# A change to a kernel

A Trainium2 kernel in Tile for eight cores. Each change is traced through the code before it is run; then its result is given, and at the end why.

## The inputs

From the reference program:

~~~python
D_MODEL = 1024
BATCH = 1
SEQ = 4096
DEPTH = 1
N_META = 16
RET_HEADS = 4
RET_WIDTH = D_MODEL // 2
RET_DV = RET_WIDTH // RET_HEADS
RET_DK = RET_DV // 2
RET_QK_WIDTH = RET_HEADS * RET_DK
CHUNK = 128
ROPE_BASE = 10000.0
POOL_WINDOWS = (2, 4, 8, 16)
POOL_GROUPS = len(POOL_WINDOWS)
POOL_WIDTH = D_MODEL // 2
POOL_CH = POOL_WIDTH // POOL_GROUPS
MIX_WIDTH = RET_WIDTH + POOL_WIDTH
IN_COLS = 2 * RET_QK_WIDTH + 2 * RET_WIDTH + POOL_WIDTH
N_GROUPS = 4
EXPERTS_PER_GROUP = 8
N_EXPERTS = N_GROUPS * EXPERTS_PER_GROUP
D_EXPERT = D_MODEL // 2
TOP_K = 2
MOE_BLOCK = 128
LN_EPS = 1e-5
GN_EPS = 1e-6
ALPHA = (2 * DEPTH) ** 0.25
BETA = (8 * DEPTH) ** -0.25
kernel_name = 'hybrid_retention_pool_hmoe'
_drawn_inputs = setup_float32
def setup_float32(seed: int = 0) -> dict:
    key = jax.random.key(0)
    ks = jax.random.split(key, 22)
    def nrm(k, shape, scale):
        return jax.random.normal(k, shape, jnp.float32) * scale
    return {
        'x': nrm(ks[0], (BATCH, SEQ, D_MODEL), 1.0),
        'meta_tokens': nrm(ks[1], (N_META, D_MODEL), 1.0),
        'ln_emb_g': 1.0 + nrm(ks[2], (D_MODEL,), 0.02),
        'ln_emb_b': nrm(ks[3], (D_MODEL,), 0.02),
        'w_in': nrm(ks[4], (DEPTH, D_MODEL, IN_COLS), D_MODEL ** -0.5),
        'pool_w': nrm(ks[5], (DEPTH, POOL_GROUPS, POOL_CH, POOL_CH), POOL_CH ** -0.5),
        'pool_b': nrm(ks[6], (DEPTH, POOL_GROUPS, POOL_CH), 0.01),
        'pool_scale': 1.0 + nrm(ks[7], (DEPTH, POOL_WIDTH), 0.02),
        'w_out': nrm(ks[8], (DEPTH, MIX_WIDTH, D_MODEL), BETA * MIX_WIDTH ** -0.5),
        'ln1_g': 1.0 + nrm(ks[9], (DEPTH, D_MODEL), 0.02),
        'ln1_b': nrm(ks[10], (DEPTH, D_MODEL), 0.02),
        'router_group_w': nrm(ks[11], (DEPTH, D_MODEL, N_GROUPS), D_MODEL ** -0.5),
        'router_group_b': nrm(ks[12], (DEPTH, N_GROUPS), 0.01),
        'router_expert_w': nrm(ks[13], (DEPTH, D_MODEL, N_EXPERTS), D_MODEL ** -0.5),
        'router_expert_b': nrm(ks[14], (DEPTH, N_EXPERTS), 0.01),
        'expert_w_gate': nrm(ks[15], (DEPTH, N_EXPERTS, D_MODEL, D_EXPERT), D_MODEL ** -0.5),
        'expert_w_up': nrm(ks[16], (DEPTH, N_EXPERTS, D_MODEL, D_EXPERT), D_MODEL ** -0.5),
        'expert_w_down': nrm(ks[17], (DEPTH, N_EXPERTS, D_EXPERT, D_MODEL), BETA * D_EXPERT ** -0.5),
        'ln2_g': 1.0 + nrm(ks[18], (DEPTH, D_MODEL), 0.02),
        'ln2_b': nrm(ks[19], (DEPTH, D_MODEL), 0.02),
    }
def setup_float32(seed=0):
    import zlib
    import numpy as np
    out = dict(_drawn_inputs(seed))
    spreads = {}
    factors = {'meta_tokens': 14.487,
     'pool_b': 7.91,
     'pool_scale': 5.467,
     'router_group_b': 19.037,
     'router_expert_b': 19.616,
     'ln2_g': 8.426,
     'ln2_b': 8.266,
     'ln_emb_b': 3.491}
    for name, (base, spread) in spreads.items():
        noise = np.random.default_rng([zlib.crc32(name.encode()), seed]).standard_normal(out[name].shape)
        drawn = base * np.exp(spread * noise) if base else spread * noise
        out[name] = __import__('jax').numpy.asarray(drawn.astype(out[name].dtype))
    for name, factor in factors.items():
        out[name] = (out[name] * factor).astype(out[name].dtype)
    return out
def setup_inputs():
    return {k: jnp.asarray(v).astype(jnp.bfloat16) for k, v in setup_float32(0).items()}
~~~

## The kernel

This version passes the check below. Parts that the changes do not touch are left out, as marked.

~~~python
import contextlib
import numpy as np
import ml_dtypes
import concourse.bass as bass
import concourse.tile as tile
from concourse import mybir
from concourse.libnrt import TRN2_NUM_CORES_PER_NODE as NODE, PhysicalAddress, get_dma_mask_from_physical, logical_to_physical_core_id
F32 = mybir.dt.float32
BF = mybir.dt.bfloat16
ALU = mybir.AluOpType
AF = mybir.ActivationFunctionType
AX = mybir.AxisListType
G8 = [list(range(8))]
P = 128
D = 1024
T = 4
NE = 32
PCW = 23 + 4 + 36 + 128 + 32 + 32 + 36 + 4
# ... lines 19 to 24 stand in the diff
NPBF = ml_dtypes.bfloat16
def input_shard_spec():
    return {}
def _consts():
    c = {}
    h = np.arange(4)
    gam = 1.0 - 2.0 ** (-5.0 - h)
    inv = 10000.0 ** (-np.arange(32, dtype=np.float64) / 32)
    pos = np.arange(4112, dtype=np.float64)
    ang = (pos[:, None] * inv[None, :].astype(np.float32).astype(np.float64))
    cos, sin = np.cos(ang), np.sin(ang)
    cosf = np.concatenate([cos, cos], 1)
    sinf = np.concatenate([-sin, sin], 1)
    i = (pos - 16) % 128
    dq = gam[None, :] ** i[:, None]
    dk = gam[None, :] ** (-i[:, None]) * 0.125
    dec = np.concatenate([dq, dk], 1)
    full = np.stack([cosf[:, None, :] * dec[:, :, None], sinf[:, None, :] * dec[:, :, None]], 1)
    full = full.reshape(4112, 2, 512)
    c["rope"] = full[16:].reshape(4096, 1024).astype(NPBF)
# ... lines 45 to 63 left out
    def rows(a):
        return np.broadcast_to(np.asarray(a, np.float64)[None, None, :], (8, 128, len(a)))
    mine = np.arange(8.0)[:, None] + 8.0 * np.arange(4)[None, :]
    c["percore"] = np.concatenate([
        wst.reshape(8, 128, 18), g128, em,
        np.broadcast_to(np.arange(8.0)[:, None, None], (8, 128, 1)),
        np.broadcast_to(mine[:, None, :], (8, 128, 4)),
        rows(np.arange(36.0)), rows(np.ones(128)), rows((np.arange(8.0)[:, None] * CAP + 1024.0 * np.arange(4)).reshape(-1)), rows(np.repeat(np.arange(8.0), 4) * (OVER - CAP) + 7.0 * CAP), rows(128.0 * np.arange(36)),
# ... lines 72 to 74 left out
    for g, w in enumerate((2, 4, 8, 16)):
# ... lines 76 to 98 left out
def load_early(k):
    nc, cp, sp = k.nc, k.cpool, k.nc.sync
    cs = _consts()
    k.dram = {n: nc.inline_tensor(v, name="c_" + n) for n, v in cs.items()}
    pid, x = k.pid, k.ins["x"]
    k.m128 = cp.tile([P, 6, 128], BF, name="m128")
    sp.dma_start(out=k.m128[:], in_=k.dram["m128"][:, :].rearrange("p (a b) -> p a b", a=6))
    k.causal, k.ident, k.tri, k.i128b, k.ones = (k.m128[:, i] for i in range(5))
    k.ptile = k.m128[:, 5, 0:64]
    k.xt = [k.big.tile([P, D], BF, name=f"x{t}", offset=(64 + 2 * t) * 1024) for t in range(T)]
    for t in range(2):
        sp.dma_start(out=k.xt[t][:], in_=x[0, bass.ds(pid * 512 + t * 128, 128), :])
    k.rows = k.apool.tile([16, 128], BF, name="rows")
    k.rows2 = k.apool.tile([8, 128], BF, name="rows2")
    sp.dma_start(out=k.rows[0:8], in_=k.ins["ln_emb_g"][:].rearrange("(k p) -> k p", p=128))
    sp.dma_start(out=k.rows[8:16], in_=k.ins["ln_emb_b"][:].rearrange("(k p) -> k p", p=128))
    k.percore = cp.tile([P, PCW], F32, name="percore")
    sp.dma_start(out=k.percore[:], in_=k.dram["percore"][bass.ds(pid * 128, 128), :])
# ... lines 117 to 127 stand in the diff
        sp.dma_start(out=k.xa[16 * half:16 * half + 16], in_=x[0, bass.ds(k.hbase, 16), :])
        sp.dma_start(out=k.xb[16 * half:16 * half + 16], in_=k.ins["meta_tokens"][:, :])
    k.rope_ext = k.big.tile([32, 2, 256], BF, name="rope_ext", offset=91 * 1024)
    sp.dma_start(out=k.rope_ext[:], in_=k.dram["rope_ext"][:, :].rearrange("p (a b) -> p a b", a=2))
    sp.dma_start(out=k.w_in[:, :, 1536:2048], in_=wi[:, :, 1536:2048])
    sp.dma_start(out=k.rows2[0:4], in_=k.ins["pool_b"][0])
    sp.dma_start(out=k.rows2[4:8], in_=k.ins["pool_scale"][0].rearrange("(k p) -> k p", p=128))
    k.band = k.apool.tile([P, 4, 3, 128], BF, name="band")
    sp.dma_start(out=k.band[:], in_=k.dram["band"][:, :].rearrange("p (a b c) -> p a b c", a=4, b=3))
    k.pool_w = k.apool.tile([P, 4, 128], BF, name="pool_w")
    sp.dma_start(out=k.pool_w[:], in_=k.ins["pool_w"][0].rearrange("g c d -> c g d"))
    sp.dma_start(out=k.w_in[:, :, 1024:1536], in_=wi[:, :, 1024:1536])
    k.w_out = k.apool.tile([P, 8, D], BF, name="w_out")
    sp.dma_start(out=k.w_out[:], in_=k.ins["w_out"][0].rearrange("(k p) c -> p k c", p=128))
    k.bc = {}
    for n in ("ln1_g", "ln1_b"):
        k.bc[n] = cp.tile([P, D], BF, name="bc_" + n)
        sp.dma_start(out=k.bc[n][:], in_=k.ins[n][0].partition_broadcast(128))
    k.rw = k.apool.tile([P, 8, 36], BF, name="rw")
    sp.dma_start(out=k.rw[:, :, 32:36], in_=k.ins["router_group_w"][0].rearrange("(k p) c -> p k c", p=128))
    sp.dma_start(out=k.rw[:, :, 0:32], in_=k.ins["router_expert_w"][0].rearrange("(k p) c -> p k c", p=128))
    k.rb = k.apool.tile([P, 36], BF, name="rb")
    sp.dma_start(out=k.rb[:, 32:36], in_=k.ins["router_group_b"][0].partition_broadcast(128))
    sp.dma_start(out=k.rb[:, 0:32], in_=k.ins["router_expert_b"][0].partition_broadcast(128))
    pc = k.percore
    k.me, k.mine, k.i36, k.onesf = pc[:, 22:23], pc[:, 23:27], pc[:, 27:63], pc[:, 63:191]
    k.own_base, k.own_over, k.i36x128, k.mhalf = pc[:, 191:223], pc[:, 223:255], pc[:, 255:291], pc[:, 291:295]
def load_expert(k, name, kb, kk):
    nc = k.nc
    t_ = k.big.tile([P, 4 * kk, 4096 // kk], BF, name=name, offset=kb * 1024)
    for g in range(4):
        nc.sync.dma_start(out=t_[:, g * kk:(g + 1) * kk], in_=k.ins[name][0, bass.ds(k.pid + 8 * g, 1)].rearrange("e (k p) c -> p (e k) c", p=128))
    return t_
def rstd(k, mv_mean, mv_var, n, w, eps, scale=1.0, name="rs"):
    nc = k.nc
    rs = k.small.tile([P, 2, w], F32, name=name)
    nc.gpsimd.tensor_scalar(rs[:n, 0], mv_var, scale * scale, eps * scale * scale, ALU.mult, ALU.add)
# ... lines 165 to 175 left out
def embed_norm(k, src, n):
# ... lines 177 to 179 left out
    xn = k.work.tile([P, D], BF, name="xn")
    nc.vector.tensor_scalar(xn[:n], src, rs[:n], nmr[:n], ALU.mult, ALU.add)
    return xn
def embed_T(k, xn, n, hT, off):
    nc = k.nc
    pt = k.ptr.tile([P, 8, 128], BF, name="tr")
    for j in range(8):
        nc.tensor.transpose(pt[:, j, :n], xn[:n, j * 128:(j + 1) * 128], k.ident[:n, :n])
    for j in range(8):
        if j % 2:
            nc.vector.tensor_scalar(hT[:, j, off:off + n], pt[:, j, :n], k.cols[:, j:j + 1], k.cols[:, 8 + j:9 + j], ALU.mult, ALU.add)
        else:
            nc.scalar.activation(hT[:, j, off:off + n], pt[:, j, :n], AF.Identity, bias=k.cols[:, 8 + j:9 + j], scale=k.cols[:, j:j + 1])
def proj(k, hT, off, n, a, b):
    nc = k.nc
    ps = k.pmm.tile([P, 512], F32, name="mm")
    for j in range(8):
        nc.tensor.matmul(ps[:n, :b - a], lhsT=hT[:, j, off:off + n], rhs=k.w_in[:, j, a:b], start=(j == 0), stop=(j == 7))
    return ps
def rope(k, ps, n, nh, tab, out, i):
    nc = k.nc
    w = nh * 64
    a, b = k.ra[i % 2], k.rb_[i % 2]
    nc.vector.tensor_tensor(a[:n, :w], ps[:n, :w], tab[:, 0, :], ALU.mult)
    pv = ps[:n, :w].rearrange("p (h s d) -> p h s d", s=2, d=32)
    bv = b[:n, :w].rearrange("p (h s d) -> p h s d", s=2, d=32)
    tv = tab[:, 1, :].rearrange("p (h s d) -> p h s d", s=2, d=32)
    for s in range(2):
        nc.vector.tensor_tensor(bv[:, :, s, :], pv[:, :, 1 - s, :], tv[:, :, s, :], ALU.mult)
    nc.gpsimd.tensor_tensor(out, a[:n, :w], b[:n, :w], ALU.add)
def kv_state(k, kt, vt, n):
    nc = k.nc
    kv = k.pmm.tile([P, 512], F32, name="mm")
# ... lines 213 to 216 left out
def phase_a(k):
    nc, ap, cp, pc = k.nc, k.apool, k.cpool, k.percore
    def early(name, shape, kb, dt=BF):
        return k.big.tile(shape, dt, name=name, offset=int(kb * 1024))
    qk = [early(f"qk{t}", [P, 512], 32 + t) for t in range(T)]
# ... lines 222 to 231 left out
    hT = ap.tile([P, 8, 512], BF, name="hT")
    mixT = ap.tile([P, 8, 512], BF, name="mixT")
    v = [ap.tile([P, 512], BF, name=f"v{t}") for t in range(T)]
    sg = [ap.tile([P, 512], BF, name=f"sg{t}") for t in range(T)]
    kvg = [ap.tile([P, 2, 128], F32, name=f"kvg{t}") for t in range(T)]
    qz = [ap.tile([P, 2, 2, 128], BF, name=f"qz{t}") for t in range(T)]
    sT = [ap.tile([P, 4, 128], BF, name=f"sT{t}") for t in range(T)]
    Rf = [ap.tile([P, 2, 128], F32, name=f"R{i}") for i in range(2)]
    Rb = [ap.tile([P, 2, 128], BF, name=f"Rb{t}") for t in range(T)]
    k.cols = ap.tile([P, 32], F32, name="cols")
    k.lg = cp.tile([P, T, 40], F32, name="lg")
    for t in range(T):
        nc.vector.memset(qz[t][:], 0.0)
    nc.vector.memset(k.lg[:, :, 36:40], -1.0e30)
    g128 = [pc[:, 18 + pr:19 + pr] for pr in range(2)]
    def cols(a, b):
        pt = k.ptr.tile([P, 8, 128], BF, name="tr")
# ... lines 249 to 255 stand in the diff
        kv = kv_state(k, qk[t][:, 256:512], v[t], P)
        for pr in range(2):
            nc.scalar.mul(kvg[t][:, pr], kv[:, pr * 128:pr * 128 + 128], g128[pr])
        if t:
            prev = kvg[0] if t == 1 else loc[t - 2]
            for pr in range(2):
                out = locb[:, pr] if t == T - 1 else loc[t - 1][:, pr]
                nc.vector.scalar_tensor_tensor(out, prev[:, pr], g128[pr], kvg[t][:, pr], ALU.mult, ALU.add)
    cols(0, 16)
    xn0 = embed_norm(k, k.xt[0][:], P)
    xn1 = embed_norm(k, k.xt[1][:], P)
    embed_T(k, xn0, P, hT, 0)
    embed_T(k, xn1, P, hT, 128)
    xn2 = embed_norm(k, k.xt[2][:], P)
    do_qk(0)
    embed_T(k, xn2, P, hT, 256)
    xn3 = embed_norm(k, k.xt[3][:], P)
    do_qk(1)
    embed_T(k, xn3, P, hT, 384)
# ... lines 275 to 287 left out
    rope(k, proj(k, hTe, 0, 32, 256, 512), 32, 4, k.rope_ext, ke[:], 0)
    do_kv(3)
    cc, every = k.cc, k.every_st
    inc = cc.remote_dma_broadcast_einops(every[:], locb[:], remote_sem=cc.sems[0], repeat="R p a b -> S p R a b")
    cc.wait_inc(cc.sems[0], inc, acquire=[every[:]])
    k.wg = load_expert(k, "expert_w_gate", 64, 8)
    nc.scalar.copy(ve[:], proj(k, hTe, 0, 32, 512, 1024)[:32])
    def qkT(t):
        pt = k.ptr.tile([P, 8, 128], BF, name="tr")
        for j in range(4):
            nc.tensor.transpose(pt[:, j], qk[t][:, j * 128:j * 128 + 128], k.ident)
# ... lines 299 to 301 left out
    def scores(t):
        sc = k.pmm.tile([P, 512], F32, name="mm")
        for pr in range(2):
            nc.tensor.matmul(sc[:, pr * 256:pr * 256 + 256], lhsT=kT[t][:, pr], rhs=qz[t][:, pr].rearrange("p a b -> p (a b)"), start=True, stop=True)
        nc.vector.tensor_tensor(sT[t][:], sc[:].rearrange("p (h i) -> p h i", h=4), k.causal.unsqueeze(1).broadcast_to([P, 4, 128]), ALU.mult)
    def do_u(t):
        nc.scalar.copy(u[t][:], proj(k, hT, t * 128, P, 1536, 2048)[:])
    def do_gate(t):
        nc.scalar.activation(sg[t][:], proj(k, hT, t * 128, P, 1024, 1536)[:], AF.Silu)
    def pool1(t):
        pp = k.pmm.tile([P, 512], F32, name="mm")
# ... lines 313 to 320 left out
    def pool2(t):
        p2 = k.pmm.tile([P, 512], F32, name="mm")
# ... lines 323 to 330 left out
    nc.scalar.copy(ue[:], proj(k, hTe, 0, 32, 1536, 2048)[:32])
# ... lines 332 to 341 left out
    nc.vector.tensor_scalar(k.cols[:, 28:32], k.cols[:, 28:32], 1.0 / ALPHA, None, ALU.mult)
    nc.vector.tensor_scalar(k.cols[:, 24:28], k.cols[:, 20:24], 1.0 / ALPHA, None, ALU.mult)
# ... lines 344 to 364 left out
    def ret_out(t):
        ro = k.pmm.tile([P, 512], F32, name="mm")
# ... lines 367 to 376 left out
    def group_norm(t, ro):
# ... lines 378 to 382 left out
        rs, nmr = rstd(k, mv[:, :, 0], mv[:, :, 1], P, 4, 1e-6, scale=ALPHA, name="grs")
# ... lines 384 to 389 left out
    def ret_T(t, rn):
        pt = k.ptr.tile([P, 8, 128], BF, name="tr")
        for h in range(4):
            nc.tensor.transpose(pt[:, h], rn[:, h * 128:h * 128 + 128], k.ident)
        nc.scalar.copy(mixT[:, 0:4, t * 128:t * 128 + 128], pt[:, 0:4])
    def out_proj(t):
        ts = slice(t * 128, t * 128 + 128)
        po = []
        for j in range(2):
            p_ = k.pmm.tile([P, 512], F32, name="mm")
            for i, kk in enumerate((4, 5, 6, 7, 0, 1, 2, 3)):
                nc.tensor.matmul(p_[:], lhsT=mixT[:, kk, ts], rhs=k.w_out[:, kk, j * 512:j * 512 + 512], start=(i == 0), stop=False)
            for kk in range(4):
                nc.tensor.matmul(p_[:, kk * 128:kk * 128 + 128], lhsT=hT[:, 4 * j + kk, ts], rhs=k.ident, start=False, stop=(kk == 3))
            po.append(p_)
        return po
    def ln1(t, po):
        h1 = cp.tile([P, D], BF, name=f"h1_{t}")
        k.h1.append(h1)
        layer_norm(k, po, h1, "ln1_g", "ln1_b", ALPHA)
        if t < T - 1:
            k.ag_h1(t)
    def logits(t):
        pt = k.ptr.tile([P, 8, 128], BF, name="tr")
        h1T = k.work.tile([P, 8, 128], BF, name="h1T")
        for j in range(8):
            nc.tensor.transpose(pt[:, j], k.h1[t][:, j * 128:j * 128 + 128], k.ident)
        nc.vector.tensor_copy(h1T[:, 0:4], pt[:, 0:4])
        nc.scalar.copy(h1T[:, 4:8], pt[:, 4:8])
        ps = k.pmm.tile([P, 512], F32, name="mm")
        for j in range(8):
            nc.tensor.matmul(ps[:, :36], lhsT=h1T[:, j], rhs=k.rw[:, j], start=(j == 0), stop=(j == 7))
        route_tile(k, t, ps)
# ... lines 423 to 426 left out
    for n in ("ln2_g", "ln2_b"):
        k.bc[n] = k.cpool.tile([P, D], BF, name="bc_" + n)
# ... lines 429 to 457 left out
def normalize(k, parts, out, g, b, rs, nmr):
    nc = k.nc
    xn = k.work.tile([P, D], BF, name="xn")
# ... lines 461 to 465 left out
def route_tile(k, t, ps):
    nc, lg = k.nc, k.lg
    nc.vector.tensor_tensor(lg[:, t, 0:36], ps[:, :36], k.rb[:], ALU.add)
# ... lines 469 to 473 left out
    nc.vector.tensor_scalar(off[:], k.i36[:, 0:4], gif[:], -1.0e30, ALU.not_equal, ALU.mult)
    msk = k.small.tile([P, 32], F32, name="emsk")
    nc.vector.tensor_tensor(msk[:].rearrange("p (g e) -> p g e", g=4), lg[:, t, 0:32].rearrange("p (g e) -> p g e", g=4), off[:].unsqueeze(2).broadcast_to([P, 4, 8]), ALU.add)
    nc.vector.max_with_indices(k.em[:, t], k.ei[:, t], msk[:])
    nc.vector.tensor_copy(k.pay[:, t], k.ei[:, t, 0:2])
def weights(k):
    nc, mp = k.nc, k.mpool
    d = mp.tile([P, T, 4], F32, name="gd")
    nc.vector.tensor_tensor(d[:], k.lg[:, :, 32:36], k.gm[:, :, 0:1].broadcast_to([P, T, 4]), ALU.subtract)
# ... lines 483 to 493 left out
    nc.vector.tensor_reduce(gs[:], th[:], AX.X, ALU.add)
    gp = mp.tile([P, T], F32, name="gp")
    nc.vector.reciprocal(gp[:], gs[:])
    k.w12 = mp.tile([P, T, 2], F32, name="w12")
    nc.vector.tensor_scalar(k.w12[:, :, 0], t2[:], 0.5, 0.5, ALU.mult, ALU.add)
    nc.vector.tensor_scalar(k.w12[:, :, 1], t2[:], -0.5, 0.5, ALU.mult, ALU.add)
    nc.vector.tensor_tensor(k.w12[:], k.w12[:], gp[:].unsqueeze(2).broadcast_to([P, T, 2]), ALU.mult)
def route(k):
    nc, mp = k.nc, k.mpool
    pt = k.ptr.tile([P, 8, 128], BF, name="tr")
    nc.tensor.transpose(pt[:8, 0], k.pay[:].rearrange("p a b -> p (a b)"), k.ident)
    payT = mp.tile([8, 128], BF, name="payT")
    nc.vector.tensor_copy(payT[:], pt[:8, 0])
    every = k.every_r
    cc = k.cc
    inc = cc.remote_dma_broadcast_einops(every[:], payT[:], remote_sem=cc.sems[1], repeat="R p f -> S p R f")
    cc.wait_inc(cc.sems[1], inc, acquire=[every[:]])
# ... lines 511 to 547 stand in the diff
    for c in range(8):
        nc.tensor.transpose(pt[:, c, 0:8], every[:, c], k.ident[:8, :8])
    E = mp.tile([P, 2, 32], BF, name="E")
    nc.vector.tensor_copy(E[:].rearrange("p v (c t) -> p c t v", c=8), pt[:, :, 0:8].rearrange("p c (t v) -> p c t v", v=2))
    MA = mp.tile([P, 5, 32], BF, name="MA")
    M2 = mp.tile([P, 4, 32], BF, name="M2")
    mine = k.mine.unsqueeze(2).broadcast_to([P, 4, 32])
    nc.vector.tensor_tensor(MA[:, 0:4], E[:, 0:1].broadcast_to([P, 4, 32]), mine, ALU.is_equal)
    nc.vector.tensor_tensor(M2[:], E[:, 1:2].broadcast_to([P, 4, 32]), mine, ALU.is_equal)
    nc.vector.tensor_tensor(MA[:, 0:4], MA[:, 0:4], M2[:], ALU.add)
    MAf = MA[:].rearrange("p a b -> p (a b)")
    ps = k.pmm.tile([P, 512], F32, name="mm")
    nc.tensor.matmul(ps[:, 256:384], lhsT=k.ones, rhs=MAf[:, 0:128], start=True, stop=True)
    nc.tensor.matmul(ps[:, 0:128], lhsT=k.tri, rhs=MAf[:, 0:128], start=True, stop=True)
    A2 = mp.tile([P, 2, 32], BF, name="A2")
    nc.vector.tensor_tensor(A2[:], MA[:, 0:2], MA[:, 2:4], ALU.add)
    nc.vector.tensor_tensor(MA[:, 4], A2[:, 0], A2[:, 1], ALU.add)
    nc.vector.tensor_tensor_scan(sinc[:, 1:129], k.onesf, ps[:, 256:384], 0.0, ALU.mult, ALU.add)
# ... lines 566 to 568 left out
    sl = mp.tile([P, 4, 32], F32, name="sl")
    nc.vector.tensor_tensor(sl[:], sinc[:, 0:128].rearrange("p (a b) -> p a b", a=4), ps[:, 0:128].rearrange("p (a b) -> p a b", a=4), ALU.add)
    nbi = mp.tile([P, 4], I32, name="nbi")
    nc.vector.tensor_scalar(nbi[:], n4[:], 1.0 / 128, 127.0 / 128 - 0.5 + 1.0 / 256, ALU.mult, ALU.add)
    nb = mp.tile([P, 5], F32, name="nb")
    nc.vector.memset(nb[:, 0:1], 0.0)
    nc.vector.tensor_tensor_scan(nb[:, 1:5], k.onesf[:, 0:4], nbi[:], 0.0, ALU.mult, ALU.add)
    adj = mp.tile([P, 4], F32, name="adj")
    nc.vector.scalar_tensor_tensor(adj[:], nb[:, 0:4], 128.0, ends[:, 0:4], ALU.mult, ALU.subtract)
    nc.vector.tensor_tensor(sl[:], sl[:], adj[:].unsqueeze(2).broadcast_to([P, 4, 32]), ALU.add)
    nc.vector.tensor_tensor(sl[:], sl[:], MA[:, 0:4], ALU.mult)
    s2 = mp.tile([P, 2, 32], F32, name="s2")
    nc.vector.tensor_tensor(s2[:], sl[:, 0:2], sl[:, 2:4], ALU.add)
    nc.vector.tensor_tensor(s2[:, 0], s2[:, 0], s2[:, 1], ALU.add)
    slot = mp.tile([P, 32], F32, name="slot")
    none = mp.tile([P, 32], F32, name="none")
    nc.vector.tensor_scalar(none[:], MA[:, 4], -128.0 * 64, 128.0 * 64, ALU.mult, ALU.add)
    nc.vector.tensor_tensor(slot[:], s2[:, 0], none[:], ALU.add)
    k.slo = mp.tile([P, 32], F32, name="slo")
    shi_i = mp.tile([P, 32], I32, name="shi_i")
    nc.vector.tensor_scalar(shi_i[:], slot[:], 1.0 / 128, -63.5 / 128, ALU.mult, ALU.add)
    nc.vector.scalar_tensor_tensor(k.slo[:], shi_i[:], -128.0, slot[:], ALU.mult, ALU.add)
# ... lines 591 to 596 stand in the diff
    nc.vector.tensor_scalar(eg[:], k.i36, nb[:, 1:2], None, ALU.is_ge)
    for g in (2, 3):
        nc.vector.scalar_tensor_tensor(eg[:], k.i36, nb[:, g:g + 1], eg[:], ALU.is_ge, ALU.add)
    k.egi = mp.tile([P, 40], I32, name="egi")
    nc.vector.tensor_copy(k.egi[:, 0:36], eg[:])
    nc.vector.tensor_copy(k.egi[:, 36:37], nb[:, 4:5])
    pr = k.pmm.tile([P, 512], F32, name="mm")
    nc.tensor.matmul(pr[:, 0:32], lhsT=k.tri, rhs=MA[:, 4], start=True, stop=True)
    rr = mp.tile([P, 32], F32, name="rr")
    r1 = mp.tile([P, 32], F32, name="rr1")
    nc.vector.tensor_scalar(r1[:], pr[:, 0:32], float(CAP), None, ALU.is_ge)
    nc.vector.tensor_tensor(rr[:], pr[:, 0:32], k.own_base, ALU.add)
    nc.vector.tensor_tensor(r1[:], r1[:], k.own_over, ALU.mult)
    nc.vector.tensor_tensor(rr[:], rr[:], r1[:], ALU.add)
    rri = mp.tile([P, 32], I32, name="rri")
    nc.vector.tensor_scalar(rri[:], rr[:], 1.0, None, ALU.add)
    rhl = mp.tile([P, 2, 32], I32, name="rhl")
    nc.vector.tensor_scalar(rhl[:, 0], rri[:], 5, None, ALU.arith_shift_right)
    nc.vector.tensor_scalar(rhl[:, 1], rri[:], 31, None, ALU.bitwise_and)
    k.V = mp.tile([P, 2, 32], BF, name="V")
    nc.vector.tensor_copy(k.V[:], rhl[:])
def max_count(k):
    nc, mp = k.nc, k.mpool
    i8 = k.i36[:, 0:8]
    pt = k.ptr.tile([P, 8, 128], BF, name="tr")
    for c in range(8):
        nc.tensor.transpose(pt[:, c, 0:8], k.every_r[:, c], k.ident[:8, :8])
    ei = mp.tile([P, 64], I32, name="mc_i")
    nc.vector.tensor_copy(ei[:].rearrange("p (c w) -> p c w", c=8), pt[:, :, 0:8])
    nc.vector.tensor_scalar(ei[:], ei[:], 7, None, ALU.bitwise_and)
    ef = mp.tile([P, 64], BF, name="mc_f")
    nc.vector.tensor_copy(ef[:], ei[:])
    oa = mp.tile([P, 8, 64], BF, name="oa")
    nc.vector.tensor_tensor(oa[:], ef[:].unsqueeze(1).broadcast_to([P, 8, 64]), i8.unsqueeze(2).broadcast_to([P, 8, 64]), ALU.is_equal)
    pc_ = k.pmm.tile([P, 512], F32, name="mm")
    nc.tensor.matmul(pc_[:], lhsT=k.ones, rhs=oa[:].rearrange("p a b -> p (a b)"), start=True, stop=True)
    cnt = mp.tile([P, 256], F32, name="cnt")
    nc.vector.tensor_reduce(cnt[:], pc_[:].rearrange("p (a b) -> p a b", b=2), AX.X, ALU.add)
    mx = mp.tile([P, 1], F32, name="mxc")
    nc.vector.tensor_reduce(mx[:], cnt[:], AX.X, ALU.max)
    k.mci = mp.tile([P, 1], I32, name="mci")
    nc.vector.tensor_copy(k.mci[:], mx[:])
def list_of(k, oh, lo, vals, name):
# ... lines 640 to 646 stand in the diff
        nc.tensor.matmul(psv, lhsT=lo[:, i], rhs=rhs[:, :, i], start=(i == 0), stop=(i == 31))
    return step, psv
def lists(k, b0):
    nc, mp = k.nc, k.mpool
# ... lines 651 to 666 stand in the diff
        step(i)
# ... lines 668 to 683 stand in the diff
            nc.tensor.transpose(pt[:, j], xg[:, j * 128:j * 128 + 128], k.ident)
        xT = wk.tile([P, 8, 128], BF, name="xT")
        nc.vector.tensor_copy(xT[:], pt[:])
        return xT
    def half(xT, w, eg):
        ps = k.pmm.tile([P, 512], F32, name="mm")
        for j in range(8):
            nc.tensor.matmul(ps[:], lhsT=xT[:, j], rhs=w[:, bass.ds(eg * 8 + j, 1)], start=(j == 0), stop=(j == 7))
        return ps
    def aT_of(a):
        pt = k.ptr.tile([P, 8, 128], BF, name="tr")
        for j in range(4):
            nc.tensor.transpose(pt[:, j], a[:, j * 128:j * 128 + 128], k.ident)
        aT = wk.tile([P, 4, 128], BF, name="aT")
        nc.vector.tensor_copy(aT[:], pt[:, 0:4])
        return aT
    def down(aT, b, eg):
        y = wk.tile([P, D], BF, name="y", bufs=3)
        for h in range(2):
            py = k.pmm.tile([P, 512], F32, name="mm")
            for j in range(4):
# ... lines 705 to 778 stand in the diff
            o = k.mwork.tile([P, D], BF, name="o")
            combine(k, t, ys[t], o)
            for arm in tc.SwitchCoreId([mybir.EngineType.Pool, mybir.EngineType.SP], n=NODE if SAME else 4 * NODE):
                place = arm.node_id_4 & 1
                rank = arm.logical % 8
                phys = [logical_to_physical_core_id((arm.logical - rank + r) % NODE, place, trn_type="TRN2") for r in range(8)]
                masks = [get_dma_mask_from_physical(p, phys[0]) for p in phys]
                to = PhysicalAddress.from_phys(phys[0])
                cc.remote_dma(land[:, rank, t], o[:], remote_sem=cc.sems[t], pid=to.pnc, routing_id=to.rid, dma_engine_mask=masks[rank])
                if rank == 0:
                    cc.wait_inc(cc.sems[t], sum(bin(m).count("1") for m in masks), acquire=[land[:, :, t]])
                    nc.sync.dma_start(out=ov[t], in_=land[:, :, t])
def gather_results(k, t):
# ... lines 792 to 798 stand in the diff
def combine(k, t, ys, o):
    nc, wk = k.nc, k.mwork
    po = []
    for h in range(2):
        hs = slice(h * 512, h * 512 + 512)
        p_ = k.pmm.tile([P, 512], F32, name="mm")
        nc.tensor.matmul(p_[:], lhsT=k.ident, rhs=k.h1[t][:, hs], start=True, stop=False)
        for j in range(2):
            nc.tensor.matmul(p_[:], lhsT=k.dg[:, t, j], rhs=ys[j][:, hs], start=False, stop=(j == 1))
        po.append(p_)
    mv = stats(k, [p[:] for p in po])
    rs = k.small.tile([P, 3], F32, name="rs2")
    nc.scalar.activation(rs[:, 0:1], mv[:, 1:2], AF.Sqrt, bias=k.eps2)
    nc.vector.reciprocal(rs[:, 1:2], rs[:, 0:1])
    nc.vector.scalar_tensor_tensor(rs[:, 2:3], mv[:, 0:1], -1.0, rs[:, 1:2], ALU.mult, ALU.mult)
    normalize(k, po, o, "ln2_g", "ln2_b", rs[:, 1:2], rs[:, 2:3])
def kernel(tc, ins, outs):
    nc = tc.nc
    k = Ctx()
    k.nc, k.tc, k.ins = nc, tc, ins
    k.pid = nc.partition_id()
    k.hbase = nc.s_assert_within((k.pid * 512 + 4080) % 4096, 0, 4080)
    k.h1all = nc.dram_tensor("h1all", [4096, D], BF)
    k.sendb = nc.dram_tensor("sendb", [T * 1024, D], BF)
    k.recvb = [nc.dram_tensor(f"recvb{t}", [1024, D], BF) for t in range(T)]
    def ag_h1(t):
        dst = k.h1all[:, :].rearrange("(r t p) d -> t p r d", t=T, p=P)[t]
        k.h1_inc += k.cc.remote_dma_broadcast_einops(dst, k.h1[t][:], remote_sem=k.cc.sems[2], repeat="R p d -> S p R d", exact_deps=True)
    k.h1_inc = 0
    k.ag_h1 = ag_h1
    with (
        tc.sbuf_pool(name="const", bufs=1) as k.cpool,
        tc.sbuf_pool(name="big", bufs=1) as k.big,
        tc.sbuf_pool(name="small", bufs=4) as k.small,
        tc.psum_pool(name="pmm", bufs=6) as k.pmm,
        tc.psum_pool(name="ptr", bufs=2) as k.ptr,
        contextlib.ExitStack() as st2,
    ):
# ... lines 837 to 840 left out
        k.ei = k.cpool.tile([P, T, 8], mybir.dt.uint32, name="ei")
        k.pay = k.cpool.tile([P, T, 2], BF, name="pay")
        with contextlib.ExitStack() as st:
            k.cc = st.enter_context(tc.collective(replica_groups=G8, shared_outs=[k.every_st[:], k.every_r[:], k.h1all[:, :]] + [r[:, :] for r in k.recvb], sems=8))
            with tc.sbuf_pool(name="work", bufs=2) as k.work, tc.sbuf_pool(name="apool", bufs=1) as k.apool:
                load_early(k)
                phase_a(k)
            k.mpool = st2.enter_context(tc.sbuf_pool(name="mpool", bufs=1, reuse_waits="tile"))
            k.mwork = st2.enter_context(tc.sbuf_pool(name="mwork", bufs=2, reuse_waits="tile"))
            k.work = k.mwork
            moe(k)
        finish(k, outs[0][0])
~~~

## The check

Each version is built for the chip and then run in the instruction-level simulator with its race detector on. The run must end, and the outputs must be finite and agree with the reference within bounds. A version can fail by a data race, a semaphore race, a deadlock, NaN or inf, wrong values, a read of memory that it has not written, or a refusal by the build. The simulator fills memory that was never written with NaN and refuses most reads of bytes that still belong to an earlier tile. Tile gives a tile its slot at its first write; tiles of one tag take their slots in the order in which the code first writes them, while other ready work may be reordered; a deadlock over slots is found when the kernel is built.

## Change 1, to the kernel above

~~~diff
--- before.py
+++ after.py
@@ -19,6 +19,8 @@
 CAP = 60
 OVER = 128 - CAP
 NB = 12
+NU = 11
+NPOOL = 9
 I32 = mybir.dt.int32
 SAME = all(logical_to_physical_core_id(c, 0, trn_type="TRN2") == logical_to_physical_core_id(c, 1, trn_type="TRN2") for c in range(NODE))
 ALPHA = 2.0 ** 0.25
@@ -117,11 +119,16 @@
     k.w_in = k.big.tile([P, 8, 2048], BF, name="w_in", offset=0)
     wi = k.ins["w_in"][0].rearrange("(k p) c -> p k c", p=128)
     sp.dma_start(out=k.w_in[:, :, 0:512], in_=wi[:, :, 0:512])
-    for t in range(2, T):
-        sp.dma_start(out=k.xt[t][:], in_=x[0, bass.ds(pid * 512 + t * 128, 128), :])
-    k.rope = k.big.tile([P, T, 2, 512], BF, name="rope", offset=72 * 1024)
-    sp.dma_start(out=k.rope[:], in_=k.dram["rope"][bass.ds(pid * 512, 512), :].rearrange("(t p) (a b) -> p t a b", p=128, a=2))
+    k.rope = [k.big.tile([P, 2, 512], BF, name=f"rope{t}", offset=(72 + 2 * t) * 1024) for t in range(T)]
+    def load_rope(t):
+        sp.dma_start(out=k.rope[t][:], in_=k.dram["rope"][bass.ds(pid * 512 + t * 128, 128), :].rearrange("p (a b) -> p a b", a=2))
+    sp.dma_start(out=k.xt[2][:], in_=x[0, bass.ds(pid * 512 + 256, 128), :])
+    load_rope(0)
+    sp.dma_start(out=k.xt[3][:], in_=x[0, bass.ds(pid * 512 + 384, 128), :])
+    load_rope(1)
     sp.dma_start(out=k.w_in[:, :, 512:1024], in_=wi[:, :, 512:1024])
+    load_rope(2)
+    load_rope(3)
     k.xa = k.big.tile([32, D], BF, name="xa", offset=81 * 1024)
     k.xb = k.big.tile([32, D], BF, name="xb", offset=83 * 1024)
     for half in range(2):
@@ -249,7 +256,7 @@
         nc.tensor.transpose(pt[:, 0, :b - a], (k.rows2 if a else k.rows)[:], k.ident[:b - a, :b - a])
         nc.vector.tensor_copy(k.cols[:, a:b], pt[:, 0, :b - a])
     def do_qk(t):
-        rope(k, proj(k, hT, t * 128, P, 0, 512), P, 8, k.rope[:, t], qk[t][:], t)
+        rope(k, proj(k, hT, t * 128, P, 0, 512), P, 8, k.rope[t], qk[t][:], t)
     def do_v(t):
         nc.scalar.copy(v[t][:], proj(k, hT, t * 128, P, 512, 1024)[:])
     def do_kv(t):
@@ -511,37 +518,6 @@
     k.ag_h1(T - 1)
     cc.wait_inc(cc.sems[2], k.h1_inc, acquire=[k.h1all[:, :]])
     weights(k)
-    i8 = k.i36[:, 0:8]
-    oi = mp.tile([P, T, 2], I32, name="oi")
-    nc.vector.tensor_copy(oi[:], k.ei[:, :, 0:2])
-    nc.vector.tensor_scalar(oi[:], oi[:], 7, None, ALU.bitwise_and)
-    eif = mp.tile([P, T, 2], F32, name="eif")
-    nc.vector.tensor_copy(eif[:], oi[:])
-    O = mp.tile([P, 2, T, 8], BF, name="O")
-    for j in range(2):
-        nc.vector.tensor_tensor(O[:, j], eif[:, :, j:j + 1].broadcast_to([P, T, 8]), i8.unsqueeze(1).broadcast_to([P, T, 8]), ALU.is_equal)
-    Os = mp.tile([P, T, 8], BF, name="Os")
-    nc.vector.tensor_tensor(Os[:], O[:, 0], O[:, 1], ALU.add)
-    ps = k.pmm.tile([P, 512], F32, name="mm")
-    nc.tensor.matmul(ps[:, 0:32], lhsT=k.tri, rhs=Os[:].rearrange("p a b -> p (a b)"), start=True, stop=True)
-    recv = mp.tile([P, 2, T], F32, name="recv")
-    tm = mp.tile([P, T, 8], F32, name="rtm")
-    rd = mp.tile([P, 2, T], F32, name="rrd")
-    for j in range(2):
-        nc.vector.tensor_tensor(tm[:], O[:, j], ps[:, 0:32].rearrange("p (a b) -> p a b", a=T), ALU.mult)
-        nc.vector.tensor_reduce(recv[:, j], tm[:], AX.X, ALU.add)
-    ej = eif[:].rearrange("p t j -> p j t")
-    nc.vector.tensor_scalar(rd[:], recv[:], float(CAP), None, ALU.is_ge)
-    nc.vector.scalar_tensor_tensor(recv[:], ej, float(CAP), recv[:], ALU.mult, ALU.add)
-    ov = mp.tile([P, 2, T], F32, name="rov")
-    nc.vector.tensor_scalar(ov[:], ej, float(OVER - CAP), 7.0 * CAP, ALU.mult, ALU.add)
-    nc.vector.tensor_tensor(rd[:], rd[:], ov[:], ALU.mult)
-    k.recv_i = mp.tile([P, 2, T], I32, name="recv_i")
-    nc.vector.tensor_tensor(k.recv_i[:], recv[:], rd[:], ALU.add)
-    k.dg = mp.tile([P, T, 2, 128], BF, name="dg")
-    for t in range(T):
-        for j in range(2):
-            nc.gpsimd.tensor_scalar(k.dg[:, t, j], k.ident, k.w12[:, t, j:j + 1], 1.0 / ALPHA, ALU.mult, ALU.mult)
     sinc = mp.tile([P, 129], F32, name="sinc")
     nc.vector.memset(sinc[:, 0:1], 0.0)
     pt = k.ptr.tile([P, 8, 128], BF, name="tr")
@@ -591,6 +567,39 @@
     k.shi = mp.tile([P, 32], F32, name="shi")
     nc.vector.tensor_tensor(k.shi[:], slot[:], k.slo[:], ALU.subtract)
     k.ps_rank, k.MA, k.nb = ps, MA, nb
+def owner_side(k):
+    nc, mp = k.nc, k.mpool
+    i8 = k.i36[:, 0:8]
+    oi = mp.tile([P, T, 2], I32, name="oi")
+    nc.vector.tensor_copy(oi[:], k.ei[:, :, 0:2])
+    nc.vector.tensor_scalar(oi[:], oi[:], 7, None, ALU.bitwise_and)
+    eif = mp.tile([P, T, 2], F32, name="eif")
+    nc.vector.tensor_copy(eif[:], oi[:])
+    O = mp.tile([P, 2, T, 8], BF, name="O")
+    for j in range(2):
+        nc.vector.tensor_tensor(O[:, j], eif[:, :, j:j + 1].broadcast_to([P, T, 8]), i8.unsqueeze(1).broadcast_to([P, T, 8]), ALU.is_equal)
+    Os = mp.tile([P, T, 8], BF, name="Os")
+    nc.vector.tensor_tensor(Os[:], O[:, 0], O[:, 1], ALU.add)
+    ps = k.pmm.tile([P, 512], F32, name="mm")
+    nc.tensor.matmul(ps[:, 0:32], lhsT=k.tri, rhs=Os[:].rearrange("p a b -> p (a b)"), start=True, stop=True)
+    recv = mp.tile([P, 2, T], F32, name="recv")
+    tm = mp.tile([P, T, 8], F32, name="rtm")
+    rd = mp.tile([P, 2, T], F32, name="rrd")
+    for j in range(2):
+        nc.vector.tensor_tensor(tm[:], O[:, j], ps[:, 0:32].rearrange("p (a b) -> p a b", a=T), ALU.mult)
+        nc.vector.tensor_reduce(recv[:, j], tm[:], AX.X, ALU.add)
+    ej = eif[:].rearrange("p t j -> p j t")
+    nc.vector.tensor_scalar(rd[:], recv[:], float(CAP), None, ALU.is_ge)
+    nc.vector.scalar_tensor_tensor(recv[:], ej, float(CAP), recv[:], ALU.mult, ALU.add)
+    ov = mp.tile([P, 2, T], F32, name="rov")
+    nc.vector.tensor_scalar(ov[:], ej, float(OVER - CAP), 7.0 * CAP, ALU.mult, ALU.add)
+    nc.vector.tensor_tensor(rd[:], rd[:], ov[:], ALU.mult)
+    k.recv_i = mp.tile([P, 2, T], I32, name="recv_i")
+    nc.vector.tensor_tensor(k.recv_i[:], recv[:], rd[:], ALU.add)
+    k.dg = mp.tile([P, T, 2, 128], BF, name="dg")
+    for t in range(T):
+        for j in range(2):
+            nc.gpsimd.tensor_scalar(k.dg[:, t, j], k.ident, k.w12[:, t, j:j + 1], 1.0 / ALPHA, ALU.mult, ALU.mult)
 def finish_route(k):
     nc, mp, MA, ps, nb = k.nc, k.mpool, k.MA, k.ps_rank, k.nb
     eg = mp.tile([P, 36], F32, name="eg")
@@ -640,7 +649,7 @@
     nc, mp = k.nc, k.mpool
     rhs = mp.tile([P, 2, 32, NB], BF, name="rhs_" + name)
     for v in range(2):
-        (nc.vector if v else nc.gpsimd).tensor_tensor(rhs[:, v], oh[:], vals[v].unsqueeze(2).broadcast_to([P, 32, NB]), ALU.mult)
+        nc.vector.tensor_tensor(rhs[:, v], oh[:], vals[v].unsqueeze(2).broadcast_to([P, 32, NB]), ALU.mult)
     ps = k.pmm.tile([P, 512], F32, name="mm")
     psv = ps[:, 0:2 * NB].rearrange("p (v b) -> p v b", v=2)
     def step(i):
@@ -651,16 +660,17 @@
     oh = mp.tile([P, 32, NB], BF, name="oh_hi")
     nc.vector.tensor_tensor(oh[:], k.shi[:].unsqueeze(2).broadcast_to([P, 32, NB]), k.i36x128[:, b0:b0 + NB].unsqueeze(1).broadcast_to([P, 32, NB]), ALU.is_equal)
     step, psv = list_of(k, oh, k.lo, (k.ptile[:, 0:32], k.ptile[:, 32:64]), "tok")
+    if b0 == 0:
+        for i in range(32):
+            (nc.gpsimd if i >= 32 - NPOOL else nc.vector).tensor_scalar(k.lo[:, i], k.i128b, k.slo[:, i:i + 1], None, ALU.is_equal)
     for i in range(32):
-        if b0 == 0:
-            nc.vector.tensor_scalar(k.lo[:, i], k.i128b, k.slo[:, i:i + 1], None, ALU.is_equal)
         step(i)
     L = mp.tile([P, 2, NB], F32, name="L")
     nc.vector.tensor_copy(L[:], psv)
-    tok = mp.tile([P, NB], I32, name="tok")
+    tok = mp.tile([P, NB], I32, name=f"tok{b0}")
     nc.vector.scalar_tensor_tensor(tok[:], L[:, 1], 128.0, L[:, 0], ALU.mult, ALU.add)
     return tok, oh
-def ret_lists(k, oh):
+def ret_lists(k, oh, b0):
     nc, mp = k.nc, k.mpool
     step, psv = list_of(k, oh, k.lo, (k.V[:, 0], k.V[:, 1]), "ret")
     for i in range(32):
@@ -668,16 +678,16 @@
     L = mp.tile([P, 2, NB], F32, name="L2")
     nc.vector.tensor_copy(L[:], psv)
     nc.vector.tensor_scalar(L[:, 1], L[:, 1], -1.0, None, ALU.add)
-    ret = mp.tile([P, NB], I32, name="ret")
+    ret = mp.tile([P, NB], I32, name=f"ret{b0}")
     nc.vector.scalar_tensor_tensor(ret[:], L[:, 0], 32.0, L[:, 1], ALU.mult, ALU.add)
     return ret
-def blocks(k, b0):
+def gather(k, tok, b, name="xg", bufs=3):
+    nc = k.nc
+    xg = k.mwork.tile([P, D], BF, name=name, bufs=bufs)
+    nc.gpsimd.indirect_dma_start(out=xg[:], out_offset=None, in_=k.h1all[:, :], in_offset=bass.IndirectOffsetOnAxis(ap=tok[:, b:b + 1], axis=0))
+    return xg
+def run_blocks(k, b0, bs, tok, ret, xg, ahead):
     nc, wk = k.nc, k.mwork
-    tok, oh = lists(k, b0)
-    def gather(b):
-        xg = wk.tile([P, D], BF, name="xg", bufs=3)
-        nc.gpsimd.indirect_dma_start(out=xg[:], out_offset=None, in_=k.h1all[:, :], in_offset=bass.IndirectOffsetOnAxis(ap=tok[:, b:b + 1], axis=0))
-        return xg
     def xT_of(xg):
         pt = k.ptr.tile([P, 8, 128], BF, name="tr")
         for j in range(8):
@@ -705,74 +715,86 @@
                 nc.tensor.matmul(py[:], lhsT=aT[:, j], rhs=k.wd[:, bass.ds(eg * 4 + j, 1), h * 512:h * 512 + 512], start=(j == 0), stop=(j == 3))
             (nc.scalar.copy if h else nc.vector.tensor_copy)(y[:, h * 512:h * 512 + 512], py[:])
         nc.gpsimd.indirect_dma_start(out=k.sendb[:, :], out_offset=bass.IndirectOffsetOnAxis(ap=ret[:, b:b + 1], axis=0), in_=y[:], in_offset=None, oob_is_err=False)
-    xg = [gather(0), gather(1)]
-    if b0 == 0:
-        finish_route(k)
-    ret = ret_lists(k, oh)
-    if b0 == 0:
-        max_count(k)
-        k.mxr = nc.values_load(k.mci[0:1, 0:1], min_val=0, max_val=128, skip_runtime_bounds_check_because="computed below 129")
-        with k.tc.If(k.mxr > CAP):
-            k.clear(8 * CAP, 1024)
-    xT = xT_of(xg[0])
-    act, eg_prev = None, None
-    for b in range(NB + 1):
-        if b < NB:
+    todo = [b for b in (*bs, *ahead) if b not in xg]
+    xT = xT_of(xg[bs[0]])
+    prev = None
+    for i, b in enumerate([*bs, None]):
+        if b is not None:
             eg = nc.values_load(k.egi[0:1, b0 + b:b0 + b + 1], engines=(mybir.EngineType.PE,), min_val=0, max_val=3, skip_runtime_bounds_check_because="computed below 4")
-            if b + 2 < NB:
-                xg.append(gather(b + 2))
+            if todo:
+                nxt = todo.pop(0)
+                xg[nxt] = gather(k, tok, nxt, "xg_ahead", 1) if nxt in ahead else gather(k, tok, nxt)
             pg = half(xT, k.wg, eg)
             sl = wk.tile([P, 512], BF, name="silu")
             nc.scalar.activation(sl[:], pg[:], AF.Silu)
-        if b:
-            aT = aT_of(act)
-        if b < NB:
+        if prev:
+            aT = aT_of(prev[0])
+        if b is not None:
             pu = half(xT, k.wu, eg)
-            act_n = wk.tile([P, 512], BF, name="act")
-            nc.vector.tensor_tensor(act_n[:], sl[:], pu[:], ALU.mult)
-            if b + 1 < NB:
-                xT = xT_of(xg[b + 1])
-        if b:
-            down(aT, b - 1, eg_prev)
-        act, eg_prev = act_n, eg
+            act = wk.tile([P, 512], BF, name="act")
+            nc.vector.tensor_tensor(act[:], sl[:], pu[:], ALU.mult)
+            if i + 1 < len(bs):
+                xT = xT_of(xg[bs[i + 1]])
+        if prev:
+            down(aT, prev[1], prev[2])
+        if b is not None:
+            prev = (act, b, eg)
+    return prev[0]
+def more_blocks(k, b0):
+    tok, oh = lists(k, b0)
+    ret = ret_lists(k, oh, b0)
+    run_blocks(k, b0, list(range(NB)), tok, ret, {0: gather(k, tok, 0), 1: gather(k, tok, 1)}, [])
 def moe(k):
     nc, tc = k.nc, k.tc
-    route(k)
+    k.lo = k.mpool.tile([P, 32, 128], BF, name="oh_lo")
+    with tc.manual_schedule(engines={mybir.EngineType.DVE}):
+        route(k)
+        tok, oh = lists(k, 0)
+        xg = {b: gather(k, tok, b) for b in range(3)}
+        finish_route(k)
+        ret = ret_lists(k, oh, 0)
+        max_count(k)
+        owner_side(k)
+    k.mxr = nc.values_load(k.mci[0:1, 0:1], min_val=0, max_val=128, skip_runtime_bounds_check_because="computed below 129")
     z = k.mpool.tile([P, D], BF, name="zero")
-    nc.scalar.mul(z[:].rearrange("p (a b) -> p a b", a=16), k.MA[:, 0:2].rearrange("p a b -> p (a b)").unsqueeze(1).broadcast_to([P, 16, 64]), 0.0)
+    nc.scalar.mul(z[:].rearrange("p (a b) -> p a b", b=8), ret[:, 0:8].unsqueeze(1).broadcast_to([P, 128, 8]), 0.0)
     def clear(a, b):
         for t in range(T):
             for q in range(a, b, P):
                 n = min(P, b - q)
                 nc.sync.dma_start(out=k.sendb[t * 1024 + q:t * 1024 + q + n, :], in_=z[:n])
-    k.clear = clear
     clear(0, 8 * CAP)
-    k.lo = k.mpool.tile([P, 32, 128], BF, name="oh_lo")
-    blocks(k, 0)
+    with tc.If(k.mxr > CAP):
+        clear(8 * CAP, 1024)
+    last = run_blocks(k, 0, list(range(NU)), tok, ret, xg, list(range(NU, NB)))
+    k.done = k.mpool.tile([P, 2], F32, name="done")
+    nc.vector.tensor_scalar(k.done[:], last[:, 0:2], 0.0, 1e-5 / (ALPHA * ALPHA), ALU.mult, ALU.add)
     regs = nc.values_load(k.egi[0:1, 36:37], min_val=0, max_val=36, skip_runtime_bounds_check_because="computed below 37")
-    with tc.If(regs > NB):
-        blocks(k, NB)
-    with tc.If(regs > 2 * NB):
-        blocks(k, 2 * NB)
+    with tc.If(regs > NU):
+        last = run_blocks(k, 0, list(range(NU, NB)), tok, ret, xg, [])
+        nc.vector.tensor_scalar(k.done[:], last[:, 0:2], 0.0, 1e-5 / (ALPHA * ALPHA), ALU.mult, ALU.add)
+        with tc.If(regs > NB):
+            more_blocks(k, NB)
+        with tc.If(regs > 2 * NB):
+            more_blocks(k, 2 * NB)
     cc = k.cc
     def a2a(t, a, b, sem):
         dst, src = k.recvb[t][a:b, :], k.sendb[t * 1024 + a:t * 1024 + b, :]
         inc = cc.remote_dma_broadcast_einops(dst.flatten(), src.flatten(), remote_sem=cc.sems[sem], rearrange="R (S c) -> S (R c)")
         return dst, inc
+    with tc.If(k.mxr > CAP):
+        sent = [a2a(t, 8 * CAP, 1024, 7) for t in range(T)]
+        cc.wait_inc(cc.sems[7], sum(i for _, i in sent), acquire=[d for d, _ in sent])
     for t in range(T):
         dst, inc = a2a(t, 0, 8 * CAP, 3 + t)
         cc.wait_inc(cc.sems[3 + t], inc, acquire=[dst])
-    with tc.If(k.mxr > CAP):
-        sent = [a2a(t, 8 * CAP, 1024, 7) for t in range(T)]
-        cc.wait_inc(cc.sems[7], sum(i for _, i in sent), acquire=[d for d, _ in sent])
 def finish(k, out):
     nc, tc = k.nc, k.tc
-    eps = k.mpool.tile([P, 2], F32, name="eps2")
-    nc.vector.memset(eps[:], 1e-5 / (ALPHA * ALPHA))
-    nc.scalar.activation(eps[:, 1:2], eps[:, 1:2], AF.Sqrt)
-    k.eps2 = eps[:, 0:1]
+    root = k.mpool.tile([P, 1], F32, name="root")
+    nc.scalar.activation(root[:], k.done[:, 1:2], AF.Sqrt)
+    k.eps2 = k.done[:, 0:1]
     land = k.big.tile([P, 8, T, D], BF, name="land", offset=32 * 1024)
-    with tc.collective(replica_groups=G8, shared_outs=[land[:]], sems=T) as cc:
+    with tc.collective(replica_groups=G8, shared_outs=[land[:]], sems=T, stream="out") as cc:
         ov = out.rearrange("(r t p) d -> t p r d", t=T, p=P)
         ys = [gather_results(k, t) for t in range(T)]
         for t in range(T):
@@ -792,7 +814,7 @@
     nc = k.nc
     ys = []
     for j in range(2):
-        yg = k.mwork.tile([P, D], BF, name=f"yg{j}", bufs=3)
+        yg = k.big.tile([P, D], BF, name=f"yg{t}{j}", offset=(4 * t + 2 * j) * 1024)
         nc.gpsimd.indirect_dma_start(out=yg[:], out_offset=None, in_=k.recvb[t][:, :], in_offset=bass.IndirectOffsetOnAxis(ap=k.recv_i[:, j, t:t + 1], axis=0))
         ys.append(yg)
     return ys
~~~

### Trace

1. Hunks, in order.
   - `NU = 11`, `NPOOL = 9` are added.
   - `k.rope` becomes four `[P, 2, 512]` tiles at 72, 74, 76 and 78 KiB, loaded by four DMAs; `do_qk` takes `k.rope[t]`.
   - The owner-side code moves from `route` to `owner_side`.
   - `list_of` builds both `rhs` halves on the vector engine. `lists` writes all of `k.lo` before the matmuls, the last 9 slices on gpsimd. The tags become `tok{b0}` and `ret{b0}`.
   - `gather`, `run_blocks` and `more_blocks` replace `blocks`; there is a new tag `xg_ahead`.
   - `moe` wraps routing in `manual_schedule` for DVE, builds `z` from `ret`, runs 11 blocks unconditionally, and nests the rest.
   - The overflow exchange on semaphore 7 moves before semaphores 3 to 6.
   - `finish` takes eps from `k.done`, and its collective gains `stream="out"`.
   - The `yg` tiles move to `big` at 0 to 16 KiB.

2. Rope. One tile is 2·512·2 = 2048 bytes, so the four cover 72 to 80 KiB; `xa` starts at 81. The rows loaded are `pid*512 + t*128`, 128 of them, reshaped to `(a b)` with a=2, the same data as the old `(t p)` view. `rope` reads `tab[:, 0, :]` and `tab[:, 1, :]`, which a `[P, 2, 512]` tile supports. `load_expert(k, "expert_w_gate", 64, 8)` later covers 64 to 96 KiB and must follow the last rope read. Each rope tile is a tracked tile, and Tile orders the overwrite after its accessors.

3. Moved owner side: does anything read its results early? `k.recv_i` is read in `gather_results` and `k.dg` in `combine`, both in `finish`. `owner_side` runs in `moe` before that. Its inputs `k.ei` and `k.w12` come from phase A and from `weights(k)`, which stays in `route`. `finish_route` unpacks `ps`, but its printed body uses only `pr`. No read precedes its write.

4. `lists(k, 0)`. With `b0 == 0`, slices 0 to 22 of `k.lo` are written on vector and 23 to 31 on gpsimd, each from `k.i128b` and a float32 `[P, 1]` of `k.slo`, all in SBUF. GpSimd's lack of PSUM access is therefore not touched. The Trainium skill does not say whether gpsimd's `tensor_scalar` has `is_equal`; the kernel uses that instruction on gpsimd with mult and add. The matmul `step(i)` reads slice i after the tracked write. `k.lo` is created before `route`, but its first write is here. Both `rhs` halves on DVE are plain SBUF operands.

5. Can the fixed DVE order lock up? The code order is route, lists, finish_route, ret_lists, max_count, owner_side.
   - In `lists`, `tensor_copy(L[:], psv)` needs 32 matmuls, which need Pool's 9 slices, which need only `k.slo` from earlier DVE work.
   - A gather needs `tok`, later than those slices, so it cannot be ready ahead of them. `k.dg` on Pool needs `w12`, produced in `route`.
   - `mm` tiles are first written in the order rank, tok, pr, ret, mc, owner: six tiles for 6 buffers, and each is read by DVE work in that same order. `tr` has 2 buffers, with one use in `route` and one in `max_count`.
   
   No DVE instruction needs a later DVE instruction.

6. `xg` slots: tag `xg` has 3 buffers, and blocks 0, 1, 2 are gathered first.
   - `run_blocks` has bs = 0..10, ahead = [11], todo = [3, ..., 10, 11].
   - `xT_of(xg[0])` is written first. Trip i=0 pops 3 into block 0's slot, whose reader has been issued.
   - Trip i=5 pops 8 into block 5's slot; block 5's transposes were written in trip 4. Trip i=7 pops 10.
   - Trip i=8 pops 11 under `xg_ahead`, bufs=1, so it takes none of the three.
   - Trip i=10 has an empty todo, and `i + 1 < len(bs)` is false. The trip with None runs only `aT_of` and `down`.
   
   Every `xg[bs[i + 1]]` exists when used: after trip i the dictionary reaches 3+i.

7. The leftover block. Inside `If(regs > NU)`, bs = [11] and `xg` already holds 11, so todo is empty; `egi` index 11 lies within the 36 columns written from `eg`. When fewer blocks exist, `tok` for block 11 is 0 from empty one-hots, a legal row of `h1all`. `more_blocks(k, 12)` and `(k, 24)` use `i36x128[:, 12:24]` and `[:, 24:36]`, within 36. They get their own `tok12`/`ret12` and `tok24`/`ret24`, so `tok0` and `ret0` are not displaced. The reused tags `oh_hi`, `rhs_*`, `L` and `L2` have no later reader of the old tile: block 11 reads only `tok`, `ret` and `xg`.

8. `down` and the return. `prev = (act, b, eg)` is set after `down(aT, prev[1], prev[2])`, so block, index and register match. With `act` at 2 buffers, trip i writes while trip i-1's tile is read by `aT_of`. `last[:, 0:2]` reads the last tile, and `x*0 + eps` is finite if the activation is finite; unused slots use row 0 of `h1all`. `k.done` is written outside the If and again inside, so it is defined on both paths.

9. Clearing. `z` viewed with `b=8` is `[P, 128, 8]`, matching `ret[:, 0:8]` broadcast; int32 values such as -1 times 0.0 give zero of either sign. All of `z` is written. `clear(0, 480)` covers rows in 128, 128, 128, 96. The overflow clear precedes every `down`, with `k.mxr` loaded after `max_count`. Both clears and the scatter name `k.sendb`, so Tile orders them. `k.clear` disappears with its only printed caller.

10. Exchange order. Can the cores disagree on the semaphore 7 branch? `k.mci` derives from `every_r`, broadcast from all eight cores, so all take the same branch. Rows 480 to 1023 and 0 to 479 are disjoint, and each semaphore has its own increments. Final gathers read `recvb[t]` after both in program order; rows beyond 480 are indexed only when a count reaches CAP.

11. `finish`. `yg{t}{j}` starts at 4t+2j KiB, last at 14, ending at 16 KiB; `land` is 8·4·1024·2 = 64 KiB at 32 to 96. They are disjoint. What earlier tile sits at 0 to 16 KiB late in the kernel is left out (the two other weight loads); the gather is a tracked write of a new tile there. `k.eps2 = k.done[:, 0:1]` holds eps, and `root` only receives a square root. The gain from dropping `yg` (2·3·2 KiB) exceeds the 2 KiB of `xg_ahead`. What `stream="out"` selects is not visible in printed lines; the first collective's stack has closed before `finish`.

12. Weighing: no printed line shows a fault. The riskiest new access is block 11's early gather, consumed in a conditional; its own tag and the `b not in xg` filter close it. Remaining doubt lies with the manual order, the nested conditionals and the stream argument. The forecast is a pass.

Verdict before the run: it passes the check (chance of passing: 77 in 100).

### Result

The version passed the check.

## Why change 1 passed

A near version deadlocked:

~~~text
concourse.bass_interp.DeadlockException: Deadlock detected!
Tile ret_2449 (needed by I-2367, BassTileConditionalBlock from kernel.py::776) is waiting for a slot of tag 'ret' (without tag= or offset=, a tile's tag is its name) of pool 'mpool' (bufs=1); all of that tag's slots are held by ret_1504.
If the tiles on a line above must be live at the same time, raise bufs= for their tag or give some of them another tag.
Core 0, ins I-3207, BassTileConditionalBlock from kernel.py::778 deadlocked waiting for instruction I-2572, InstDMACopy from kernel.py::717 to complete in instruction I-3207
[cut]
~~~

From that version to this one:

~~~diff
--- before.py
+++ after.py
@@ -668,8 +668,8 @@
     L = mp.tile([P, 2, NB], F32, name="L")
     nc.vector.tensor_copy(L[:], psv)
-    tok = mp.tile([P, NB], I32, name="tok")
+    tok = mp.tile([P, NB], I32, name=f"tok{b0}")
     nc.vector.scalar_tensor_tensor(tok[:], L[:, 1], 128.0, L[:, 0], ALU.mult, ALU.add)
     return tok, oh
-def ret_lists(k, oh):
+def ret_lists(k, oh, b0):
     nc, mp = k.nc, k.mpool
     step, psv = list_of(k, oh, k.lo, (k.V[:, 0], k.V[:, 1]), "ret")
@@ -679,10 +679,10 @@
     nc.vector.tensor_copy(L[:], psv)
     nc.vector.tensor_scalar(L[:, 1], L[:, 1], -1.0, None, ALU.add)
-    ret = mp.tile([P, NB], I32, name="ret")
+    ret = mp.tile([P, NB], I32, name=f"ret{b0}")
     nc.vector.scalar_tensor_tensor(ret[:], L[:, 0], 32.0, L[:, 1], ALU.mult, ALU.add)
     return ret
-def gather(k, tok, b):
-    nc = k.nc
-    xg = k.mwork.tile([P, D], BF, name="xg", bufs=3)
+def gather(k, tok, b, name="xg", bufs=3):
+    nc = k.nc
+    xg = k.mwork.tile([P, D], BF, name=name, bufs=bufs)
     nc.gpsimd.indirect_dma_start(out=xg[:], out_offset=None, in_=k.h1all[:, :], in_offset=bass.IndirectOffsetOnAxis(ap=tok[:, b:b + 1], axis=0))
     return xg
@@ -724,5 +724,5 @@
             if todo:
                 nxt = todo.pop(0)
-                xg[nxt] = gather(k, tok, nxt)
+                xg[nxt] = gather(k, tok, nxt, "xg_ahead", 1) if nxt in ahead else gather(k, tok, nxt)
             pg = half(xT, k.wg, eg)
             sl = wk.tile([P, 512], BF, name="silu")
@@ -743,5 +743,5 @@
 def more_blocks(k, b0):
     tok, oh = lists(k, b0)
-    ret = ret_lists(k, oh)
+    ret = ret_lists(k, oh, b0)
     run_blocks(k, b0, list(range(NB)), tok, ret, {0: gather(k, tok, 0), 1: gather(k, tok, 1)}, [])
 def moe(k):
@@ -753,5 +753,5 @@
         xg = {b: gather(k, tok, b) for b in range(3)}
         finish_route(k)
-        ret = ret_lists(k, oh)
+        ret = ret_lists(k, oh, 0)
         max_count(k)
         owner_side(k)
~~~

The place that could most easily have broken is `more_blocks` nested inside `with tc.If(regs > NU):`. The first list's `ret` is still an operand there: block 11's `down` scatters with `ret[:, b:b + 1]`, inside the outer arm. The nested arm then writes a new `ret`.

In the near version both were `name="ret"` in `mpool`, with bufs=1. The message says ret_2449, needed by conditional block I-2367, waits for a slot of tag 'ret' "held by ret_1504". By the line numbers of the hunks, kernel.py::776 is `with tc.If(regs > NB):`, the first nested arm; the only `ret` written before it is the first list's, so that is ret_1504. The message adds that I-3207, at 778 the arm `with tc.If(regs > 2 * NB):`, waits for I-2572, an InstDMACopy from kernel.py::717, which is the scatter in `down`; which block's scatter it is, the message does not name.

The cycle follows: ret_1504 is released only after all its accessors, one of them in the outer conditional, which Tile schedules as a unit and which cannot finish before its nested arm; that arm needs the slot.

The deciding rule, from the message and the code: tiles live at the same time need separate slots. Here `name=f"ret{b0}"` gives ret0, ret12 and ret24 their own tags. `tok` gets the same change, but its case is weaker: the last reader of the first list's `tok` is block 11's early gather, before the outer conditional. Block 11's `xg` moves to `xg_ahead`; whether a shared `xg` tag alone would deadlock is not run.

The near version's deadlock was found in building, so it gave no program.

On a chip. No chip run of this version is shown, and a pass in the simulator leaves that open.

The trace in hindsight. Step 7 decided it: own tags, "so `tok0` and `ret0` are not displaced". It names the right line but no slot cycle. Step 12 ranks block 11's gather as riskiest and leaves the nested conditionals only as a doubt.

False steps:
- Step 5, "one use in `route` and one in `max_count`": `route` creates two `tr` tiles, the payload transpose and the eight `every` transposes, so three in all. The conclusion survives.
- Step 7, "block 11 reads only `tok`, `ret` and `xg`": it also reads `k.egi` and the expert weights, and inside the conditional it does not read `tok`, since its gather was issued earlier.

Step 10, "only when a count reaches CAP", is loose rather than false: the test `is_ge` is on the rank, and the exchange runs when `k.mxr > CAP`.

Step 11 left open, for left-out lines and an unseen argument, the earlier tiles at 0 to 16 KiB and `stream="out"`; the pass settles both for the simulator.

To carry over. When work that reads a bufs=1 tile written before a Tile conditional moves into that conditional, check whether an arm nested in it first writes another tile of the same tag; if so, separate tags or more bufs avoid the deadlock.
